# Block of gated convolution, linear recurrent branch, mixing and gated feed-forward

A Trainium2 kernel in Tile, and a series of changes to it. Each change is traced through the code, then its result is given.

The kernel runs a block on 512 tokens: RMS norm, an input projection, a 31-tap convolution branch, a gated linear recurrence, a mixing projection and a gated feed-forward. Activations and weights are split into a high and a low `F32R` part, and a product of two such pairs is as a rule three matmuls accumulated in a PSUM bank. Weight chunks are loaded into four rotating raw tiles and cast into five `hl` tiles; activations share 63 long slots. An opening block under `manual_schedule` normalises four row tiles, transposes them on the PE into `turned` banks, writes them as `h1p`, and starts four early `z` banks, three of them in halves of 256 columns. Engines are ordered by dependencies tracked from the order in which the code issues its accesses.

## The inputs

The reference program's inputs, by name, type and shape:

~~~text
x: float32 [1, 512, 1024]
norm1_g: float32 [1, 1024]
w_in: float32 [1, 1024, 6656]
b_in: float32 [1, 6656]
conv_dw_w: float32 [1, 31, 1024]
conv_dw_b: float32 [1, 1024]
conv_ln_g: float32 [1, 1024]
conv_ln_b: float32 [1, 1024]
conv_w_out: float32 [1, 1024, 1024]
conv_b_out: float32 [1, 1024]
lru_conv_w: float32 [1, 4, 1280]
lru_conv_b: float32 [1, 1280]
lru_wa: float32 [1, 16, 80, 80]
lru_ba: float32 [1, 1280]
lru_wx: float32 [1, 16, 80, 80]
lru_bx: float32 [1, 1280]
lru_lambda: float32 [1, 1280]
lru_w_out: float32 [1, 1280, 1024]
w_mix_out: float32 [1, 1024, 1024]
norm2_g: float32 [1, 1024]
ffn_w1: float32 [1, 1024, 2816]
ffn_w3: float32 [1, 1024, 2816]
ffn_w2: float32 [1, 2816, 1024]
norm_f_g: float32 [1024]
~~~

## The kernel

This version passes the check below. Parts that the changes do not touch are left out, as marked.

~~~python
from contextlib import ExitStack, nullcontext
import concourse.bass as bass
import concourse.tile as tile
from concourse import mybir
from concourse.masks import make_identity
from concourse._compat import with_exitstack
F32 = mybir.dt.float32
F32R = mybir.dt.float32r
AF = mybir.ActivationFunctionType
ALU = mybir.AluOpType
P = 128
T = 512
D = 1024
DC = 1024
DR = 1280
DF = 2816
KC = 31
KL = 4
EPS = 1e-6
LRU_C = 8.0
NH, HB = 16, 80
NT = T // P
ND = D // P
NR = DR // P
NF = DF // P
SLOTS, SHORT = 63, 5
RAW = 4
HL = 5
AHEAD = 4
BEHIND = 5
WARM = 13
PACK = HB // 2
ROWS_G = HB + PACK
MEAN_LAG, LAG = 9, 7
LANE_IN, LANE_OUT, XB_LAG, STEP_ROOM, LOAD_AHEAD, GATE_LAG = 3, 0, 1, 8.3, 2, 2
PIECES = 3
OUT_PIECES = {0: "1", 1: "111", 2: "01", 3: "11", 4: "111", 5: "101", 6: "111", 7: "111", 8: "101", 9: "101", 10: "100"}
SEVEN = (1, 2, 3, 4, 5, 6, 7, 8, 9, 10)
BEGUN, BEGUN_LATER = (1, 2), (3,)
SUMS_AT, SUMS_STEP, SUMS_LAG, STORE_LAG = 3, 3, 2, 2
STORED_LAG = 3
SUMS_DENSE, SUMS_OWN, SUMS_EACH = 22, 40, (56, 68)
F_LATE, F_AT, OUT_MIX, MIX_LATE_LAG, LATE_LAG = 2, 6, 1, 2, 8
OUT_IN = 0
KEPT = {2: 1, 3: 2, 4: 3, 5: 4, 6: 5, 7: 6, 8: 7, 9: 7, 10: 7}
ROWS = [
    ("norm1_g", 8), ("b_in", 52), ("conv_dw_b", 8), ("conv_ln_g", 8), ("conv_ln_b", 8),
    ("conv_b_out", 8), ("lru_conv_b", 10),
    ("lru_lambda", 10), ("norm2_g", 8), ("lru_conv_w", 40),
    ("conv_dw_w", 248),
]
def head_rows(h):
    c0, c1, out = HB * h, HB * h + HB, []
    while c0 < c1:
        n = min(c1, P * (c0 // P + 1)) - c0
        out.append((c0 // P, c0 % P, c0 - HB * h, n))
        c0 += n
    return out
@with_exitstack
def tile_block(ctx, tc, a, out):
    nc = tc.nc
    pool = lambda name, bufs, **k: ctx.enter_context(tc.tile_pool(name=name, bufs=bufs, **k))
    consts = pool("consts", 1)
    raws = pool("raws", RAW)
    hls = pool("hls", HL)
    wsums = pool("wsums", PIECES)
    psum = pool("psum", 6, space=bass.MemoryType.PSUM)
    psum2 = pool("psum2", 2, space=bass.MemoryType.PSUM)
    def tiles(tag, bufs):
        p_ = pool(tag, bufs)
        return lambda name, dtype=F32: p_.tile([P, T], dtype, tag=tag, name=name)
    longt, shortt = tiles("long", SLOTS), tiles("short", SHORT)
    def pairt(name, dtype=F32R):
        return longt(f"{name}h", dtype), longt(f"{name}l", dtype)
    def bank(name):
        return psum.tile([P, T], F32, tag="mm", name=name)
    def bank2(name):
        return psum2.tile([P, T], F32, tag="cv", name=name)
    vec, act, pe, pool_e = nc.vector, nc.scalar, nc.tensor, nc.gpsimd
    newest = {}
    put_off = []
    def sub(eng, o, x, y):
        return eng.tensor_tensor(out=o, in0=x, in1=y, op=ALU.subtract)
    def split_to(h, l, full, eng, copy=act.copy):
        copy(h, full)
        if eng is None:
            put_off.append((l, full, h.bitcast(F32)))
            return h, l
        last = sub(eng, l, full, h.bitcast(F32))
        newest["sub" if eng is pool_e else "low"] = last.ins
        return h, l
    def first_parts(h, l, full):
        for cs in (slice(0, T), slice(T, 2 * T)):
            (pool_e if cs.start else vec).tensor_copy(h[:, cs], full[:, cs])
            newest["sub"] = sub(pool_e, l[:, cs], full[:, cs], h[:, cs].bitcast(F32)).ins
        return h, l
    def copy_halves(h, full):
        act.copy(h[:, :T], full[:, :T])
        act.copy(h[:, T:], full[:, T:])
    def lows_put_off(behind):
        while put_off:
            with tc.issue_after(behind):
                sub(vec, *put_off.pop(0))
    def split(name, full, eng, p_=None, copy=act.copy):
        p_ = p_ or pairt(name)
        return split_to(*p_, full, eng, copy)
    chunks = []
    held = {}
    emitted = [0]
    loaded_raw = {}
    def wchunk(key, src, kt, cols, where="hl", lo=pool_e, after=None):
        chunks.append((key, src, kt, cols, where, lo, after))
    def load_chunk(i):
        key, src, kt, cols = chunks[i][:4]
        raw = raws.tile([P, 1024], F32, tag="raw", name=f"raw_{key}")
        if i == 0:
            for k in range(0, kt, 4):
                nc.sync.dma_start(raw[:, k * cols : (k + 4) * cols].rearrange("p (k n) -> p k n", k=4), src[:, k : k + 4, :])
        elif callable(src):
            src(raw)
        else:
            newest["load"] = newest["any"] = nc.sync.dma_start(raw[:, : kt * cols].rearrange("p (k n) -> p k n", k=kt), src).ins
        loaded_raw[i] = raw
    def emit_chunk():
        key, src, kt, cols, where, lo, after = chunks[emitted[0]]
        if emitted[0] not in loaded_raw:
# ... lines 127 to 131 left out
        if where == "gate":
            hl = hls.tile([P, 2, 1024], F32R, tag="hl", name=f"hl_{key}")
# ... lines 134 to 136 left out
        elif where == "hl":
            hl = hls.tile([P, 2, 1024], F32R, tag="hl", name=f"hl_{key}")
            if emitted[0] == 1:
                h, l = first_parts(hl[:, 0, :n], hl[:, 1, :n], rv)
            else:
                h, l = split_to(hl[:, 0, :n], hl[:, 1, :n], rv, lo, act.copy if emitted[0] > 2 else copy_halves)
            held[key] = (h.rearrange("p (k n) -> p k n", k=kt), l.rearrange("p (k n) -> p k n", k=kt))
        else:
            held[key] = [
                split_to(longt(f"{key}h{i}", F32R), longt(f"{key}l{i}", F32R), rv[:, i * T : (i + 1) * T], lo)
                for i in range(2)
            ]
    def emit_to(n):
        while emitted[0] < min(len(chunks), n):
            emit_chunk()
    def weights(key, ahead=AHEAD):
        i = next(i for i, c in enumerate(chunks) if c[0] == key)
        emit_to(i + 1 + ahead)
        newest["at"] = i
        return held.pop(key)
    w_in = a["w_in"][0].rearrange("(k p) n -> p k n", p=P)
    def w_in_chunk(m):
        wchunk(f"in{m}", w_in[:, :, m * P : (m + 1) * P], ND, P, lo=vec if len(chunks) == 1 else pool_e)
    GLU, RX, RG, GA, GB = 0, 16, 26, 36, 44
    gate_view = lambda v: v.rearrange("p (g e m n) -> p g e m n", g=2, e=2, m=2)
    def gate_chunk(q):
        def load(raw):
            v = gate_view(raw[:, :640])
            for g, name in enumerate(("lru_wa", "lru_wx")):
                w = a[name][0, 2 * q : 2 * q + 2]
                nc.sync.dma_start(v[PACK:ROWS_G, g, :, 0, :], w.rearrange("h r c -> r h c"))
                nc.sync.dma_start(v[:PACK, g].rearrange("p e m n -> p (e m) n"), w.rearrange("h (m r) c -> r (h m) c", m=2))
        def below(rv, h):
            x, y_ = (gate_view(v)[:ROWS_G] for v in (rv, h))
            act.copy(y_[:, :, :, 0, :], x[:, :, :, 0, :])
            sub(pool_e, y_[:, :, :, 1, :], x[:, :, :, 0, :], y_[:, :, :, 0, :].bitcast(F32))
            newest["sub"] = pool_e.tensor_copy(y_[:PACK, :, :, 1, :], x[:PACK, :, :, 1, :]).ins
        wchunk(f"gate{q}", load, 1, 640, where="gate", after=below)
    ORDER = """u0 u1 rx0 rx1 gb0 rx2 u2 gb1 h0 rx3 h1 h2 u3 rx4 h3 u4 h4 gb2 h5 rx5 h6 rg0 rx6 h7 u5 rx7 h8 gb3 rg1 rg2 rx8 h9 h10 rg3 gb4 u6 h11 rx9 h12 u7 h13 gb5 rg4 rg5 rg6 ga0 gb6 h14 ga1 gb7 ga2 rg7 h15 ga3 rg8 ga4 ga5 rg9 ga6 ga7""".split()
    ORDER = [(t.rstrip("0123456789"), int(t.lstrip("abcdefghijklmnopqrstuvwxyz"))) for t in ORDER]
# ... lines 177 to 186 left out
    for j in range(8):
        for hf in range(2):
            wchunk(f"lo{j}_{hf}", lru_out[:, 5 * hf : 5 * hf + 5, j * P : (j + 1) * P], 5, P, lo=vec)
    conv_out = a["conv_w_out"][0].rearrange("(k p) n -> p k n", p=P)
    for j in [0, 4, 1, 5, 2, 6, 3, 7]:
        wchunk(f"co{j}", conv_out[:, :, j * P : (j + 1) * P], ND, P, lo=vec)
    dram = ctx.enter_context(tc.tile_pool(name="dram", bufs=1, space=bass.MemoryType.DRAM))
    IN_PLACE = ("t2", "t1", "t4", "t3")
    class Quartered:
        def __init__(self, name, w, kh, lo, parts=(), step=None, on_pool=(), put_off=()):
            self.name, self.w, self.kh = name, w, kh
            self.step = step or 1
            self.tile = lambda k, i: k + kh * i if self.step == 1 else 2 * k + i
            self.parts = {n: [None] * kh for n in parts}
            self.all_sums = [dram.tile([P, 4, T], F32, tag=f"{name}t_{k}", name=f"{name}t_{k}") for k in range(kh)]
            self.sums = {(n, k): self.all_sums[k][:, i, :] for i, n in enumerate(IN_PLACE) if n not in parts for k in range(kh)}
            self.at = {}
            def quarter(n, k):
                if n[0] == "t":
                    return self.sums[n, k]
                i, h = int(n[1]) - 1, int(n[2]) - 1
                return w[:, self.tile(k, i), h * T : (h + 1) * T]
            def chunk(key, of):
                def load(raw_t):
                    for i, q in enumerate(of):
                        nc.sync.dma_start(raw_t[:, i * T : (i + 1) * T], quarter(*q))
                for i, q in enumerate(of):
                    self.at[q] = (f"{name}{key}", i)
                wchunk(f"{name}{key}", load, len(of), T, lo=None if key in put_off else pool_e if key in on_pool else lo)
            for p_ in (("b11", "t1", "b21"), ("t2", "t3", "b22"), ("t4",)):
                p_ = [n for n in p_ if n not in parts]
# ... lines 218 to 222 left out
        def order(self):
            return [self.tile(k, i) for k in range(self.kh) for i in range(2)]
        def get(self, k, *names, ahead=AHEAD):
            out = []
            for n in names:
                if n in self.parts:
                    out.append(self.parts[n][k])
                    continue
                key, i = self.at[n, k]
                if key not in self.loaded:
                    self.loaded[key] = weights(key, ahead)
                h, l = self.loaded[key]
                out.append((h[:, i, :], l[:, i, :]))
            return out
        loaded = {}
        def make_sums(self, k):
            q = [raws.tile([P, 1024], F32, tag="raw", name=f"{self.name}ws{k}_{i}") for i in range(2)]
            for i, v in enumerate(q):
                nc.sync.dma_start(v, self.w[:, self.tile(k, i), :])
            (q11, q12), (q21, q22) = ((v[:, :T], v[:, T:]) for v in q)
            sub(vec, q22, q22, q12)
            sub(vec, q12, q12, q11)
            vec.tensor_tensor(out=q11, in0=q22, in1=q11, op=ALU.add)
            sub(vec, q21, q21, q11)
            if not self.parts:
                for i, v in enumerate(q):
                    nc.sync.dma_start(self.all_sums[k][:, 2 * i : 2 * i + 2, :], v.rearrange("p (m n) -> p m n", m=2))
                return
            for n, v in (("t1", q12), ("t2", q11), ("t3", q22), ("t4", q21)):
                if n in self.parts:
                    self.parts[n][k] = split(f"{self.name}{n}{k}", v, vec)
                else:
                    nc.sync.dma_start(self.sums[n, k], v)
    mixq = Quartered("mx", a["w_mix_out"][0].rearrange("(k p) n -> p k n", p=P), ND // 2, vec, ("t1", "t4"), put_off=("b22_2",))
    w1 = a["ffn_w1"][0].rearrange("(k p) n -> p k n", p=P)
    w3 = a["ffn_w3"][0].rearrange("(k p) n -> p k n", p=P)
    KF = NF // 2
    f_sums = {k: dram.tile([P, 2, 2, 1024], F32, tag=f"fs{k}", name=f"fs{k}") for k in SEVEN}
    def f_quarter(n, k, w_, c0, c1):
        c, j = 4 * (int(n[1]) - 1), 2 * k + int(n[2]) - 1
        return w_[:, c + c0 : c + c1, j * P : (j + 1) * P]
    WHERE = {
# ... lines 265 to 267 left out
    def f_both(n, k, lo=vec):
        def load(raw_t):
            for i, w_ in enumerate((w1, w3)):
                if n[0] == "b":
                    src = f_quarter(n, k, w_, 0, 4)
                else:
                    c, e, _ = WHERE[n]
                    src = f_sums[k][:, i, int(c[1]), :].rearrange("p (k n) -> p k n", k=4)[:, :, e * P : (e + 1) * P]
                newest["any"] = nc.sync.dma_start(raw_t[:, i * T : (i + 1) * T].rearrange("p (k n) -> p k n", k=4), src).ins
        wchunk(f"f{n}_{k}", load, 8, P, lo=lo)
    def f_chunks(k, some=("b2", "t0", "t1")):
        for n in some:
            for i, w_ in enumerate((w1, w3)):
                if n == "b2":
                    src = w_[:, 4:8, 2 * k * P : 2 * (k + 1) * P]
                else:
                    src = f_sums[k][:, i, int(n[1]), :].rearrange("p (k n) -> p k n", k=4)
                wchunk(f"f{n}{i}_{k}", src, 4, 2 * P, lo=vec)
    def f_piece(k, i, c):
        quarters = (w1, w3)[i].rearrange("p (h n) c -> p n h c", n=2)[:, c, :, 2 * k * P : 2 * (k + 1) * P]
        return f"{k}_{i}_{c}", [quarters], f_sums[k][:, i].rearrange("p m (k c n) -> p c m k n", k=2, c=2)[:, c]
    def o_piece(k, c):
        four = outq.w.rearrange("p (k h) (e n) -> p h k e n", h=2, e=2)
        cs = slice(256 * c, 256 * c + 256)
        return f"o{k}_{c}", [four[:, h, k, :, cs] for h in range(2)], outq.all_sums[k][:, :, cs]
    def piece_load(name, halves, queue=nc.sync):
        raw = wsums.tile([P, 1024], F32, tag="wsum", name=f"fws{name}")
        n = 1024 // len(halves)
        for h, src in enumerate(halves):
            queue.dma_start(raw[:, h * n : h * n + n].rearrange("p (e n) -> p e n", n=256), src)
        return raw
# ... lines 299 to 308 left out
    def piece_store(raw, dest, queue=nc.sync):
        if len(dest.shape) == 4:
            dest = dest.rearrange("p m k n -> p (m k) n")
        return queue.dma_start(dest, raw.rearrange("p (m n) -> p m n", n=256))
# ... lines 313 to 333 left out
                    def stores():
                        with tc.issue_after(newest["load"]):
                            piece_store(raw, dest)
# ... lines 337 to 343 left out
    for k in BEGUN:
        for n in ("b11", "b21"):
            f_both(n, k, pool_e if (n, k) == ("b11", 2) else None if k == BEGUN[0] else vec)
    for k in BEGUN:
        f_both("t4", k, vec if k == BEGUN[0] else pool_e)
    for k in range(KF):
        if k in BEGUN + BEGUN_LATER:
# ... lines 351 to 356 left out
        else:
            for j in (2 * k, 2 * k + 1):
                wchunk(f"f1_{j}", w1[:, :, j * P : (j + 1) * P], ND, P, lo=vec if j else pool_e)
                wchunk(f"f3_{j}", w3[:, :, j * P : (j + 1) * P], ND, P, lo=vec)
            if k + 1 in SEVEN:
                for j in BEGUN_LATER:
# ... lines 363 to 365 left out
    x2_kept = [[dram.tile([P, T], F32, tag=f"x2k{t}{h}", name=f"x2k{t}{h}") for h in range(2)] for t in range(NT)]
    n_rows = sum(n for _, n in ROWS)
    n_first = ROWS[0][1]
    par = consts.tile([P, n_rows], F32, name="par")
    row_at = lambda c: (0, c) if c < n_first else (1 + (c - n_first) // P, (c - n_first) % P)
    at, col, parts = 0, {}, []
    for name, n in ROWS:
# ... lines 373 to 380 left out
        at += n
    rowt = [longt(f"rows{b}") for b in range(row_at(n_rows - 1)[0] + 1)]
    heads_b = longt("rowsh")
    pool_e.memset(heads_b[: 2 * NH, :P], 0.0)
    def load_head_rows():
        for g, name in enumerate(("lru_ba", "lru_bx")):
            nc.sync.dma_start(heads_b[g * NH : (g + 1) * NH, :HB], a[name][0].rearrange("(h p) -> h p", p=HB))
    def load_rows(i, queue=nc.sync):
        lo, m, src = parts[i]
        b, r = row_at(lo)
        queue.dma_start(rowt[b][r : r + m, :P], src)
    x_nat = a["x"].rearrange("b (t p) d -> p (b t) d", p=P)
    wide = [wsums.tile([P, 1024], F32, tag="wsum", name=f"x{t}") for t in range(PIECES)]
    xt = [[w[:, :T], w[:, T:]] for w in wide] + [[longt(f"x{t}{h}") for h in range(2)] for t in range(PIECES, NT)]
    def load_x(t):
        if t < PIECES:
            nc.sync.dma_start(wide[t], x_nat[:, t, :])
            return
        for h in range(2):
            nc.sync.dma_start(xt[t][h], x_nat[:, t, h * T : (h + 1) * T])
    eps_t = consts.tile([P, 1], F32, name="eps_t")
    vec.memset(eps_t, EPS)
    warm = consts.tile([P, 1], F32, name="warm")
    act.activation(warm, eps_t, AF.Sqrt)
    first = [i for i, (lo, _, _) in enumerate(parts) if lo < n_first]
    for i in first:
        load_rows(i, nc.scalar)
    bh = consts.tile([HB, 2 * NH], F32, name="bh")
    ident = consts.tile([P, P], F32, name="ident")
    make_identity(nc, ident)
    ones = consts.tile([P, P], F32, name="ones")
    vec.memset(ones, 1.0)
    onesr = consts.tile([P, P], F32R, name="onesr")
    act.copy(onesr, ones)
    wp = bank2("warm")
    for _ in range(WARM):
        pe.matmul(wp[:, :P], ones, ones, start=True, stop=True)
    load_x(0)
    load_x(1)
    def rows_turned(c0, c1):
        pt = bank2(f"par_ps{c0}")
        for c in range(c0, c1, P):
            m = min(P, c1 - c)
            pe.transpose(pt[:, c - c0 : c - c0 + m], rowt[row_at(c)[0]][:m, :P], ident[:m, :m])
        at = T - 2 * NH
        if c0:
            pe.transpose(pt[:, at:], heads_b[: 2 * NH, :P], ident[: 2 * NH, : 2 * NH])
        (vec.tensor_copy if c0 else act.copy)(par[:, c0:c1], pt[:, : c1 - c0])
        if c0:
            act.activation(bh, pt[:HB, at:], AF.Copy, scale=0.5)
    def pc(name, i):
        return par[:, col[name] + i : col[name] + i + 1]
    def mm3(ps, ws, xs, lo_last=False):
        n = 3 * len(ws)
        i = 0
        three = [((wh, xh), (wh, xl), (wl, xh)) for (wh, wl), (xh, xl) in zip(ws, xs)]
        if lo_last:
            three = [q[:2] for q in three] + [q[2:] for q in three]
        for l, r in (q for qs in three for q in qs):
            pe.matmul(ps, l, r, start=i == 0, stop=i == n - 1)
            i += 1
    def w_tiles(key, kt, ahead=AHEAD):
        h, l = weights(key, ahead)
        return [(h[:, k, :], l[:, k, :]) for k in range(kt)]
    stats = consts.tile([P, 3 * NT, 3], F32, name="stats")
    n_stats = [0]
    def rstd_mean(ss):
        vec.tensor_scalar(out=ss[:, 0:1], in0=ss[:, 0:1], scalar1=1.0 / D, scalar2=EPS, op0=ALU.mult, op1=ALU.add)
    def rstd_begin(half, junk, mean=True):
        i = n_stats[0]
        n_stats[0] += 1
        ss, r = stats[:, i, :2], stats[:, i, 2:3]
        act.activation(junk, half, AF.Square, accum_out=ss[:, 0:1])
        if mean:
            rstd_mean(ss)
        return ss, r
    def rstd_end(begun, half, junk, invert=True):
        ss, r = begun
        act.activation(junk, half, AF.Square, accum_out=ss[:, 1:2])
        newest["root"] = act.activation(r, ss[:, 1:2], AF.Sqrt, scale=1.0 / D, bias=ss[:, 0:1]).ins
        if invert:
            vec.reciprocal(r, r)
        return r
    def rstd_of(halves, junk, between=None):
        begun = rstd_begin(halves[0], junk[0])
        if between:
            between()
        return rstd_end(begun, halves[1], junk[1])
    def turn_half(name, rows, gname, dest, hf, bk, some):
        cs = slice(hf * 256, hf * 256 + 256)
        for c in some:
            ps = bk[c % len(bk)](f"{name}{hf}{c}")
            for t in range(2):
                src = rows[2 * hf + t][c // 4][:, (c % 4) * P : (c % 4 + 1) * P]
                pe.transpose(ps[:, t * P : (t + 1) * P], src, ident)
            g = pc(gname, c)
            h, l = (v[:, cs] for v in dest[c])
            last_h = act.activation(h, ps[:, :256], AF.Copy, scale=g)
            last = vec.scalar_tensor_tensor(out=l, in0=ps[:, :256], scalar=g, in1=h.bitcast(F32), op0=ALU.mult, op1=ALU.subtract)
        return last_h.ins, last.ins
    def spot(c, ps):
        return ((c % 4, c // 4 * 256), ((0, 1, 2, 0, 3, 4, 5, 3)[c], c in (3, 7) and 256))[len(ps) == 6]
    def turn_rows(t, ps, half=None):
        some = (range(ND), (0, 3, 1, 2, 4, 7, 5, 6))[len(ps) == 6]
        for c in some if half is None else some[4 * half : 4 * half + 4]:
            b, at = spot(c, ps)
            at += P * (t % 2)
            pe.transpose(ps[b][:, at : at + P], xt[t][c // 4][:, (c % 4) * P : (c % 4 + 1) * P], ident)
    def turned_parts(hf, ps, some=range(ND)):
        cs = slice(hf * 256, hf * 256 + 256)
        for c in some:
            g = pc("norm1_g", c)
            b, at = spot(c, ps)
            p_ = ps[b][:, at : at + 256]
            h, l = (v[:, cs] for v in h1p[c])
            act.activation(h, p_, AF.Copy, scale=g)
            vec.scalar_tensor_tensor(out=l, in0=p_, scalar=g, in1=h.bitcast(F32), op0=ALU.mult, op1=ALU.subtract)
    def parts_of(pair_tiles, cs=slice(0, T)):
        return [(h[:, cs], l[:, cs]) for h, l in pair_tiles]
    h1p = [pairt(f"h1{c}") for c in range(ND)]
    def half_sum(t):
        i = n_stats[0]
        n_stats[0] += 1
        ss, r = stats[:, i, :2], stats[:, i, 2:3]
        vec.tensor_tensor_reduce(out=shortt(f"n1j{t}1"), in0=xt[t][1], in1=xt[t][1], scale=1.0 / D, scalar=EPS, op0=ALU.mult, op1=ALU.add, accum_out=ss[:, 1:2])
        return ss, r
    def root(t, begun):
        ss, r = begun
        act.activation(shortt(f"n1j{t}0"), xt[t][0], AF.Square, accum_out=ss[:, 0:1])
        act.activation(r, ss[:, 0:1], AF.Sqrt, scale=1.0 / D, bias=ss[:, 1:2])
        return r
    def first_sums(t):
        return root(t, half_sum(t))
    def scale_half(t, h, r, on_act=False):
        if on_act:
            act.activation(xt[t][h], xt[t][h], AF.Copy, scale=r)
        else:
            vec.tensor_scalar(out=xt[t][h], in0=xt[t][h], scalar1=r, scalar2=None, op0=ALU.mult)
    HALVES = [slice(0, 256), slice(256, 512)]
    EARLY = 2
    EARLY_IN = [(GLU + j + 8 * o) for j in range(EARLY) for o in range(2)]
    early = []
    def early_first(between):
        m = EARLY_IN[0]
        early.append((m, w_tiles(f"in{m}", ND, 0), bank(f"z{m}")))
        _, ws, ps = early[0]
        order = [(0, 0), (0, 1), (1, 0), (0, 2), (1, 1), (0, 3), (1, 2), (2, 0), (2, 1), (2, 2), (0, 4), (2, 3), (1, 3), (0, 5)]
        order += [(1, 4), (0, 6), (1, 5), (2, 4), (0, 7), (2, 5), (2, 6), (1, 6), (2, 7), (1, 7)]
        xs = parts_of(h1p, HALVES[0])
        for n, (m, c) in enumerate(order):
            (wh, wl), (xh, xl) = ws[c], xs[c]
            l, r = ((wh, xh), (wh, xl), (wl, xh))[m]
            pe.matmul(ps[:, HALVES[0]], l, r, start=n == 0, stop=n == len(order) - 1)
            if n == 0:
                between()
    def early_mm(i, hf):
        m = EARLY_IN[i]
        if hf == 0:
            early.append((m, w_tiles(f"in{m}", ND, 0), bank(f"z{m}")))
        _, ws, ps = early[i]
        mm3(ps[:, HALVES[hf]], ws, parts_of(h1p, HALVES[hf]), lo_last=hf == 0)
    def early_whole(i):
        m = EARLY_IN[i]
        early.append((m, w_tiles(f"in{m}", ND, 0), bank(f"z{m}")))
        mm3(early[i][2], early[i][1], parts_of(h1p), lo_last=True)
    ET = mybir.EngineType
    with tc.manual_schedule(engines={ET.PE, ET.Activation, ET.DVE, ET.SP, ET.Pool}):
        turned = [(bank if q < 5 else bank2)(f"tx0{q}") for q in range(6)]
        r0 = first_sums(0)
        vec.reciprocal(r0, r0)
        r1 = first_sums(1)
        scale_half(0, 0, r0)
        turn_rows(0, turned, 0)
        scale_half(0, 1, r0, True)
        rows_turned(0, n_first)
        vec.reciprocal(r1, r1)
        scale_half(1, 0, r1)
        turn_rows(1, turned, 0)
        emit_to(1)
        scale_half(1, 1, r1)
        turn_rows(0, turned, 1)
        load_chunk(1)
        load_x(2)
        load_x(3)
        load_chunk(2)
        load_chunk(3)
        turned_parts(0, turned, range(4))
        early_first(lambda: (turn_rows(1, turned, 1), turned_parts(0, turned, range(4, ND))))
        r2 = half_sum(2)
        emit_to(2)
        root(2, r2)
        early_mm(1, 0)
        vec.reciprocal(r2[1], r2[1])
        junk = [shortt(f"n1j3{h}") for h in range(2)]
        r3 = rstd_begin(xt[3][0], junk[0])
        for h in range(2):
            scale_half(2, h, r2[1])
        turned = [(bank2, bank)[q // 2](f"tx1{q}") for q in range(4)]
        turn_rows(2, turned)
        r3 = rstd_end(r3, xt[3][1], junk[1])
        for h in range(2):
            scale_half(3, h, r3)
        emit_to(3)
        load_head_rows()
        for i in range(len(parts)):
            if i not in first:
                load_rows(i)
        turn_rows(3, turned)
        emit_to(4)
        turned_parts(1, turned)
        early_mm(2, 0)
        early_mm(0, 1)
        rows_turned(n_first, n_rows)
        for m, n in ((GLU, 16), (GB, 8)):
            cols = par[:, col["b_in"] + m : col["b_in"] + m + n]
            act.activation(cols, cols, AF.Copy, scale=0.5)
        for i in (1, 2):
            early_mm(i, 1)
        early_whole(3)
    h1 = parts_of(h1p)
    sm = consts.tile([P, 4, NR], F32, name="sm")
    c4, c8 = (consts.tile([P, NR], F32, name=n) for n in ("c4", "c8"))
    def decay_rates():
        lam = par[:, col["lru_lambda"] : col["lru_lambda"] + NR]
        ps = bank("sm")
        neg, ab, inv, po = (ps[:, i * NR : i * NR + NR] for i in range(4))
        lo, e, s, s2 = (sm[:, i, :] for i in range(4))
        vec.tensor_scalar(out=neg, in0=lam, scalar1=-1.0, scalar2=None, op0=ALU.mult)
        vec.tensor_tensor(out=ab, in0=lam, in1=neg, op=ALU.max)
        vec.tensor_scalar(out=lo, in0=neg, scalar1=0.0, scalar2=None, op0=ALU.max)
        act.activation(e, ab, AF.Exp, scale=-1.0)
        act.activation(inv, e, AF.Copy, bias=2.0)
        vec.reciprocal(inv, inv)
        vec.tensor_tensor(out=s, in0=inv, in1=e, op=ALU.mult)
        act.activation(s2, s, AF.Square)
        n_terms = 9
        act.activation(po, s2, AF.Copy, scale=1.0 / (2 * n_terms - 1))
        for k in range(n_terms - 2, 0, -1):
            vec.scalar_tensor_tensor(out=po, in0=po, scalar=1.0 / (2 * k + 1), in1=s2, op0=ALU.add, op1=ALU.mult)
        vec.scalar_tensor_tensor(out=po, in0=po, scalar=1.0, in1=s, op0=ALU.add, op1=ALU.mult)
        vec.scalar_tensor_tensor(out=po, in0=po, scalar=2.0, in1=lo, op0=ALU.mult, op1=ALU.add)
        vec.tensor_scalar(out=c8, in0=po, scalar1=-LRU_C / 2, scalar2=None, op0=ALU.mult)
        vec.tensor_scalar(out=c4, in0=po, scalar1=-LRU_C / 4, scalar2=None, op0=ALU.mult)
    def b_in(m):
        return pc("b_in", m)
    ready = {m: ps for m, _, ps in early}
    def in_mm(m):
        if m in ready:
            return ready.pop(m)
        ws = w_tiles(f"in{m}", ND, 0)
        ps = bank(f"z{m}")
        mm3(ps, ws, h1)
        return ps
# ... lines 634 to 636 left out
    def dw(c, s):
        return pc("conv_dw_w", (KC - 1 - s) * 8 + c)
    def conv_lane(k):
        for c in range(k, 8, 2):
# ... lines 641 to 646 left out
            for s in range(1, KC):
                vec.scalar_tensor_tensor(out=acc[:, s:], in0=u[c][:, : T - s], scalar=dw(c, s), in1=acc[:, s:], op0=ALU.mult, op1=ALU.add)
                yield True
            if len(ended) == 1:
                total.append(longt("lnmt"))
            if ended:
                vec.tensor_tensor(out=total[0], in0=total[0] if len(ended) > 1 else ended[0], in1=acc, op=ALU.add)
            ended.append(u[c])
            yield len(ended) > 1
            for _ in range(LANE_OUT):
                yield False
            act.copy(u[c], acc)
            yield False
    def column_mean(name, tot, scale):
        ps = bank2(f"{name}p")
        for i, v in enumerate(tot):
            pe.matmul(ps, onesr, v, start=i == 0, stop=i == 1)
        act.activation(ps, ps, AF.Copy, scale=scale)
        return ps
    def conv_norm():
        tot = split("lnms", total[0], vec)
        yield True
        for _ in range(MEAN_LAG):
            yield True
        mean = column_mean("lnm", tot, 1.0 / DC)
        yield True
        tot = bank2("lnvt")
        for c in range(8):
            sub(vec, u[c], u[c], mean)
            q = tot if c == 0 else shortt(f"sq{c}")
            act.activation(q, u[c], AF.Square)
            yield True
            if c:
                vec.tensor_tensor(out=tot, in0=tot, in1=q, op=ALU.add)
                yield True
        tot = split("lnvs", tot, vec)
        yield True
        for _ in range(LAG):
            yield True
        rs = column_mean("lnv", tot, 1.0 / DC)
        act.activation(rs, rs, AF.Sqrt, bias=eps_t)
        vec.reciprocal(rs, rs)
        for _ in range(6):
            yield True
        for c in range(8):
            vec.tensor_tensor(out=u[c], in0=u[c], in1=rs, op=ALU.mult)
            yield True
            act.activation(u[c], u[c], AF.Silu, scale=pc("conv_ln_g", c), bias=pc("conv_ln_b", c))
            un.append(split(f"un{c}", u[c], vec))
            yield True
    lanes += [conv_lane(0), conv_lane(1)]
    norm = conv_norm()
    def beside_one():
        for _ in range(4 * len(lanes)):
# ... lines 701 to 704 left out
            if made:
                return True
            if not lanes:
                break
        return not lanes and next(norm, False)
    def run_beside(n):
        for _ in range(n):
            if not beside_one():
                break
            room[0] -= 1
    def later(steps, after=0):
        held_back.append([at_step[0] + after, steps])
# ... lines 717 to 729 left out
    def stt(cost=1, **k):
        room[0] -= cost
        return vec.scalar_tensor_tensor(**k)
    def tt(cost=1, **k):
        room[0] -= cost
        return vec.tensor_tensor(**k)
    def step(base, j):
        ps = in_mm(base + j)
        at_step[0] += 1
        room[0] = min(room[0], 0) + STEP_ROOM
        return ps
    def end_step():
        load_ahead()
        run_due()
        cast_ahead()
        run_beside(int(max(room[0], 0)))
    def move(f, *args):
        f(*args)
        yield 0
    def glu(j, pv, pg):
        act.activation(pv, pv, AF.Identity, scale=0.5, bias=b_in(GLU + j))
        sg = shortt(f"sg{j}")
        act.activation(sg, pg, AF.Tanh, scale=0.5, bias=b_in(GLU + 8 + j))
        yield 0
        uj = longt(f"u{j}")
        stt(out=uj, in0=sg, scalar=1.0, in1=pv, op0=ALU.add, op1=ALU.mult)
        u.append(uj)
# ... lines 757 to 796 left out
    def heads(h, banks):
        for g, ps in enumerate(banks):
            t = longt(f"tg{h}_{g}")
            act.activation(t[:HB], ps[:HB], AF.Tanh, scale=0.5, bias=bh[:, g * NH + h : g * NH + h + 1])
            later(move(turn_back, h, g, t), 1)
            yield 0
    def turn_back(h, g, t):
        for tl, r, o, n in head_rows(h):
            if (tl, g) not in turned_back:
                turned_back[tl, g] = longt(f"th{tl}_{g}")
            nc.sync.dma_start(turned_back[tl, g][r : r + n, :], t[o : o + n, :])
            rows_back[tl] = rows_back.get(tl, 0) + n
            if rows_back[tl] == 2 * P:
                later(gates(tl), GATE_LAG)
# ... lines 811 to 822 left out
    def gates(j):
        th, i_ = (turned_back.pop((j, g)) for g in range(2))
        r_ = bank(f"gr{j}")
        A = longt(f"ea{j}")
# ... lines 827 to 839 left out
    def cast_ahead():
        to = min(newest["at"] + AHEAD, emitted[0] + 2)
        emit_to(to)
    def load_ahead():
        at = newest["at"] + AHEAD
        for i in range(at, at + LOAD_AHEAD):
            if i < len(chunks) and i not in loaded_raw and i >= emitted[0]:
                load_chunk(i)
# ... lines 848 to 861 left out
    def sig(base, j, ps, dest, name):
        dest[j] = longt(f"{name}{j}")
        act.activation(dest[j], ps, AF.Sigmoid, bias=b_in(base + j))
        yield 0
    def half_sig(j, ps):
        sgb[j] = longt(f"sgb{j}")
        act.activation(sgb[j], ps, AF.Tanh, scale=0.5, bias=b_in(GB + j))
        yield 0
# ... lines 870 to 928 left out
    LO, HI = HALVES
    class Sevenfold:
        def __init__(self, q, lag=0, behind=False):
            self.lag, self.kept, self.behind = lag, 0, behind
            self.q, self.uv, self.ops, self.waiting = q, [], [], []
            self.name, self.kh = q.name, q.kh
        def tile(self, j, make):
            k, i = (j % self.kh, j // self.kh) if self.q.step == 1 else divmod(j, 2)
            if i == 0:
                self.uv.append((longt(f"{self.name}u{k}"), longt(f"{self.name}v{k}")))
            for dst, cs in zip(self.uv[k], HALVES):
                make(cs, dst[:, HALVES[i]])
            if i:
                self.waiting.append((k, *self.uv[k]))
                self.release(self.kept)
        def release(self, keep=0):
            while len(self.waiting) > keep:
                self.pair(*self.waiting.pop(0))
        def pair(self, k, ua, va):
# ... lines 948 to 957 left out
            self.ops.append((u_, sp, e, va))
        def product(self, banks, i, x_, w_, start, stop, again=False, cs=slice(0, T)):
            (xh, xl), (wh, wl) = x_, w_
            ts = slice(i * P, (i + 1) * P)
            for n, (l_, r_) in enumerate(((xh, wh), (xh, wl), (xl, wh))):
                pe.matmul(banks[i][:, cs], l_[:, ts], r_[:, cs], start=start and n == 0, stop=stop and n == 2, skip_group_check=again)
        def run(self, sums, begun, end):
# ... lines 965 to 968 left out
            def split_late():
                k = len(late)
                if k < kh:
                    late.append((split(f"{n}eb{k}", self.ops[k][2], vec), split(f"{n}vb{k}", self.ops[k][3], vec)))
# ... lines 973 to 989 left out
            def second(k, wb22, wt2, wt3):
                e, va = late[k]
                todo = [(r7, quarter(e, HI), wt3), (r1, quarter(va, LO), wt2), (r2, quarter(e, LO), wb22)]
                ends = k == kh - 1
                order = [(r, i) for i in range(2) for r in (1, 2)] + [(0, 0), (0, 1)] if ends else [(r, i) for r in range(3) for i in range(2)]
                for r, i in order:
                    self.product(todo[r][0], i, *todo[r][1:], r != 1 and k == 0, ends, r == 1)
            def third(i, ks, closing=kh - 1, cs=slice(0, T), banks=None, opening=None):
                for k in ks:
                    self.product(banks or r1, i, quarter(late[k][1], HI), *get(k, "t4"), k == opening, k == closing, not banks, cs)
# ... lines 1000 to 1012 left out
    for n, j in enumerate(mixq.order()):
# ... lines 1014 to 1018 left out
        m7.tile(j, lambda cs, dst: add(dst, o[:, cs], yb[j][:, cs]))
# ... lines 1020 to 1033 left out
    f_full = []
    def full(dst, c, cs):
        newest["full"] = pool_e.tensor_tensor(out=dst, in0=h2p[c][0][:, cs].bitcast(F32), in1=h2p[c][1][:, cs].bitcast(F32), op=ALU.add).ins
    def mix_end(second, plus, r1, r2, r7, third):
        made = []
        def store():
            with tc.issue_after(newest["any"]):
                piece_store(*made.pop(0))
# ... lines 1042 to 1047 left out
        def scale(t, i, r):
            newest["scaled"] = vec.tensor_scalar(out=sc[t][i], in0=x2[t][i], scalar1=r, scalar2=None, op0=ALU.mult).ins
        def scaled(t, h, some=(0, 1)):
            r = rstd_end(begun[t], x2[t][h], sc[t][h])
            for i in range(2):
                if i in some:
                    scale(t, i, r)
                nc.sync.dma_start(x2_kept[t][i][:, :], x2[t][i])
            return r
# ... lines 1057 to 1096 left out
    def due_sums():
        while sums_due:
            with tc.issue_after(newest["now"]), tc.issue_after(newest["low"]):
                piece_sums(*sums_due.pop(), vec)
# ... lines 1101 to 1114 left out
    def ffn_out(j, p1, p3):
        s_ = shortt(f"si{j}")
        act.activation(s_, p1, AF.Silu)
        def make(cs, dst):
            newest["now"] = vec.tensor_tensor(out=dst, in0=s_[:, cs], in1=p3[:, cs], op=ALU.mult).ins
        o7.tile(j, make)
# ... lines 1121 to 1124 left out
    def f_inputs():
        for k in range(4):
# ... lines 1127 to 1136 left out
            for n, p_, cs in (("s1", s12, LO), ("s2", s12, HI), ("s3", s34, LO), ("s4", s34, HI)):
                f_in[n].append(tuple(v[:, cs] for v in p_))
    def f_product(k, got, ps, x_, w_, again=False, ahead=AHEAD, between=None):
        both = w_ == "b11" or k in BEGUN + BEGUN_LATER and w_ not in ("t2", "t1")
        n, e, first = WHERE.get(w_, (None,) * 3)
# ... lines 1142 to 1162 left out
    def out_of(c, dst):
        act.activation(c[:, LO], c[:, LO], AF.Silu)
        newest["now"] = vec.tensor_tensor(out=dst, in0=c[:, LO], in1=c[:, HI], op=ALU.mult).ins
    class Seven:
        def __init__(self, k):
            self.k, self.got, self.c21 = k, {}, None
            self.uv = longt(f"ou{k}"), longt(f"ov{k}")
        def half(self, bank_2=bank2, between=None, **kw):
            k = self.k
            self.r1, self.r2 = bank(f"fr1_{k}"), bank_2(f"fr2_{k}")
            f_product(k, self.got, self.r1, "a11", "b11", **kw)
            if not between:
                self.copy()
            f_product(k, self.got, self.r2, "a12", "b21", between=between, **kw)
        def copy(self):
            self.c11 = shortt(f"c11_{self.k}")
            act.copy(self.c11, self.r1)
        def first(self):
            add(self.c11, self.r2, self.c11)
            out_of(self.c11, self.uv[0][:, LO])
        def fourth(self, c):
            if c == 0:
                self.t4, self.r4 = weights(f"ft4_{self.k}", 0), bank(f"fr4_{self.k}")
            xh, xl = f_in["a22"][c]
            for i in range(2):
                h, l = (v[:, 4 * i + c, :] for v in self.t4)
                for m, (lw, rx_) in enumerate(((h, xh), (h, xl), (l, xh))):
                    pe.matmul(self.r4[:, HALVES[i]], lw, rx_, start=not (i or c or m), stop=bool(i and c == 3 and m == 2), skip_group_check=True)
        def fourth_end(self):
            self.c21 = longt(f"c21_{self.k}")
            act.copy(self.c21, self.r4)
# ... lines 1194 to 1296 left out
    def finish(t):
        o = [shortt(f"of{t}{i}") for i in range(2)]
        def scaled(i):
            vec.tensor_tensor(out=o[i], in0=x2[t][i], in1=gf[i], op=ALU.mult)
        def between():
            for i in range(2):
                scaled(i)
# ... lines 1304 to 1308 left out
    def finish_both(plus, r1, third, ks):
        split = ks[-2]
        to = lambda cs, b_: add(x2[3][0][:, cs], b_[:, cs], x2[3][0][:, cs])
        with tc.manual_schedule(engines={ET.PE, ET.Activation, ET.DVE, ET.SP}):
# ... lines 1313 to 1345 left out
            nc.scalar.dma_start(o_nat[:, 3, T:], o[3][1])
    def out_end(second, plus, r1, r2, r7, third):
        kh, hold = outq.kh, 5
        second()
# ... lines 1350 to 1365 left out
_INS = [
# ... lines 1367 to 1371 left out
_OUTS = [((1, T, D), "float32")]
def kernel(**inputs):
# ... lines 1374 to 1380 left out
    for name in _INS:
        arr = _np.ascontiguousarray(inputs[name])
        arrays[f"in_{name}_dram"] = arr
        args[name] = nc.dram_tensor(f"in_{name}_dram", arr.shape, _mybir.dt.from_np(arr.dtype), kind="ExternalInput").ap()
    outs = [
        nc.dram_tensor(f"out_{i}_dram", shape, _mybir.dt.from_np(_np.dtype(dtype)), kind="ExternalOutput").ap()
# ... lines 1387 to 1393 left out
~~~

## The check

Each version is built for the chip and then run in the instruction-level simulator with its race detector on. The run must end, and the outputs must be finite and agree with the reference within bounds. A version can fail by a data race (a PSUM bank conflict among them), a semaphore race, a deadlock, NaN or inf, wrong values, a read of memory that it has not written, or a refusal by the build. The simulator fills memory that was never written with NaN and refuses most reads of bytes that still belong to an earlier tile. Tile gives a tile its slot at its first write; tiles of one tag take their slots in the order in which the code first writes them, while other ready work may be reordered; a deadlock over slots is found when the kernel is built.

## Change 1, to the kernel above

~~~diff
--- before.py
+++ after.py
@@ -28,7 +28,7 @@
 HL = 5
 AHEAD = 4
 BEHIND = 5
-WARM = 13
+WARM = 8
 PACK = HB // 2
 ROWS_G = HB + PACK
 MEAN_LAG, LAG = 9, 7
@@ -89,14 +89,18 @@
         last = sub(eng, l, full, h.bitcast(F32))
         newest["sub" if eng is pool_e else "low"] = last.ins
         return h, l
+    first_steps = []
     def first_parts(h, l, full):
-        for cs in (slice(0, T), slice(T, 2 * T)):
-            (pool_e if cs.start else vec).tensor_copy(h[:, cs], full[:, cs])
+        def cast(cs):
+            vec.tensor_copy(h[:, cs], full[:, cs])
+        def low(cs):
             newest["sub"] = sub(pool_e, l[:, cs], full[:, cs], h[:, cs].bitcast(F32)).ins
+        for f in (cast, low):
+            first_steps.append([lambda f=f, cs=cs: f(cs) for cs in (slice(0, T), slice(T, 2 * T))])
         return h, l
     def copy_halves(h, full):
         act.copy(h[:, :T], full[:, :T])
-        act.copy(h[:, T:], full[:, T:])
+        pool_e.tensor_copy(h[:, T:], full[:, T:])
     def lows_put_off(behind):
         while put_off:
             with tc.issue_after(behind):
@@ -486,7 +490,7 @@
             b, at = spot(c, ps)
             at += P * (t % 2)
             pe.transpose(ps[b][:, at : at + P], xt[t][c // 4][:, (c % 4) * P : (c % 4 + 1) * P], ident)
-    def turned_parts(hf, ps, some=range(ND)):
+    def turned_parts(hf, ps, some=range(ND), between={}):
         cs = slice(hf * 256, hf * 256 + 256)
         for c in some:
             g = pc("norm1_g", c)
@@ -495,6 +499,19 @@
             h, l = (v[:, cs] for v in h1p[c])
             act.activation(h, p_, AF.Copy, scale=g)
             vec.scalar_tensor_tensor(out=l, in0=p_, scalar=g, in1=h.bitcast(F32), op0=ALU.mult, op1=ALU.subtract)
+            for f in between.get(c, ()):
+                f()
+    def norm_sum(c):
+        h, l = (v[:, HALVES[0]].bitcast(F32) for v in h1p[c])
+        hn = shortt(f"hn{c}")[:, HALVES[0]]
+        vec.tensor_tensor(out=hn, in0=h, in1=l, op=ALU.add)
+        return hn
+    def norm_scale(c, hn, by):
+        vec.tensor_tensor(out=hn, in0=hn, in1=by, op=ALU.mult)
+        act.copy(h1p[c][0][:, HALVES[0]], hn)
+    def norm_low(c, hn):
+        h, l = (v[:, HALVES[0]] for v in h1p[c])
+        sub(pool_e if c % 2 else vec, l, hn, h.bitcast(F32))
     def parts_of(pair_tiles, cs=slice(0, T)):
         return [(h[:, cs], l[:, cs]) for h, l in pair_tiles]
     h1p = [pairt(f"h1{c}") for c in range(ND)]
@@ -520,25 +537,26 @@
     EARLY = 2
     EARLY_IN = [(GLU + j + 8 * o) for j in range(EARLY) for o in range(2)]
     early = []
-    def early_first(between):
+    def early_first():
         m = EARLY_IN[0]
         early.append((m, w_tiles(f"in{m}", ND, 0), bank(f"z{m}")))
         _, ws, ps = early[0]
-        order = [(0, 0), (0, 1), (1, 0), (0, 2), (1, 1), (0, 3), (1, 2), (2, 0), (2, 1), (2, 2), (0, 4), (2, 3), (1, 3), (0, 5)]
-        order += [(1, 4), (0, 6), (1, 5), (2, 4), (0, 7), (2, 5), (2, 6), (1, 6), (2, 7), (1, 7)]
+        order = [(0, 0), (0, 1), (0, 2), (1, 0), (0, 3), (1, 1), (0, 4), (0, 5), (2, 0), (1, 2), (2, 1), (0, 6), (2, 2), (1, 3)]
+        order += [(0, 7), (2, 3), (1, 4), (1, 5), (2, 4), (2, 5), (1, 6), (2, 6), (2, 7), (1, 7)]
         xs = parts_of(h1p, HALVES[0])
         for n, (m, c) in enumerate(order):
             (wh, wl), (xh, xl) = ws[c], xs[c]
             l, r = ((wh, xh), (wh, xl), (wl, xh))[m]
             pe.matmul(ps[:, HALVES[0]], l, r, start=n == 0, stop=n == len(order) - 1)
-            if n == 0:
-                between()
     def early_mm(i, hf):
         m = EARLY_IN[i]
         if hf == 0:
             early.append((m, w_tiles(f"in{m}", ND, 0), bank(f"z{m}")))
         _, ws, ps = early[i]
         mm3(ps[:, HALVES[hf]], ws, parts_of(h1p, HALVES[hf]), lo_last=hf == 0)
+    def early_scaled(i, by):
+        z = early[i][2][:, HALVES[0]]
+        vec.tensor_tensor(out=z, in0=z, in1=by, op=ALU.mult)
     def early_whole(i):
         m = EARLY_IN[i]
         early.append((m, w_tiles(f"in{m}", ND, 0), bank(f"z{m}")))
@@ -548,29 +566,27 @@
         turned = [(bank if q < 5 else bank2)(f"tx0{q}") for q in range(6)]
         r0 = first_sums(0)
         vec.reciprocal(r0, r0)
-        r1 = first_sums(1)
-        scale_half(0, 0, r0)
-        turn_rows(0, turned, 0)
-        scale_half(0, 1, r0, True)
+        turn_rows(0, turned)
         rows_turned(0, n_first)
-        vec.reciprocal(r1, r1)
-        scale_half(1, 0, r1)
-        turn_rows(1, turned, 0)
+        s1 = half_sum(1)
+        turn_rows(1, turned)
         emit_to(1)
-        scale_half(1, 1, r1)
-        turn_rows(0, turned, 1)
+        casts, lows = first_steps
+        casts[0]()
+        lows[0]()
         load_chunk(1)
         load_x(2)
         load_x(3)
         load_chunk(2)
         load_chunk(3)
-        turned_parts(0, turned, range(4))
-        early_first(lambda: (turn_rows(1, turned, 1), turned_parts(0, turned, range(4, ND))))
+        turned_parts(0, turned, between={0: (casts[1], lows[1])})
+        early_first()
+        emit_to(2)
+        r1 = root(1, s1)
         r2 = half_sum(2)
-        emit_to(2)
         root(2, r2)
+        vec.reciprocal(r2[1], r2[1])
         early_mm(1, 0)
-        vec.reciprocal(r2[1], r2[1])
         junk = [shortt(f"n1j3{h}") for h in range(2)]
         r3 = rstd_begin(xt[3][0], junk[0])
         for h in range(2):
@@ -580,7 +596,10 @@
         r3 = rstd_end(r3, xt[3][1], junk[1])
         for h in range(2):
             scale_half(3, h, r3)
-        emit_to(3)
+        vec.reciprocal(r1, r1)
+        spread = longt("rspread")
+        for t, r in enumerate((r0, r1)):
+            vec.tensor_scalar(out=spread[:, t * P : (t + 1) * P], in0=ones, scalar1=r, scalar2=None, op0=ALU.mult)
         load_head_rows()
         for i in range(len(parts)):
             if i not in first:
~~~

The first two row tiles are transposed unscaled, `first_parts` becomes deferred steps, `copy_halves` casts its second half on `pool_e`, scaling helpers and `spread` are added, the matmul order changes and `WARM` drops to 8. Two things are to be checked: whether `r0` and `r1` reach every product taken from the first 256 columns of `h1p`, and whether both halves of the first chunk are complete before `early_first` reads them.

`turn_rows(0, turned)` and `turn_rows(1, turned)` now transpose `xt[0]` and `xt[1]` with no `scale_half` on either, and `turned_parts(0, ...)` multiplies only by `norm1_g`. Columns 0 to 255 of each `h1p[c]` hold the gain times the raw input. Apart from their own reciprocals, `r0` and `r1` are read only to write `spread`. `spread`, `norm_sum`, `norm_scale`, `norm_low` and `early_scaled` are names that the diff introduces, and no added line reads or calls them. `early_first`, `early_mm(1, 0)`, `early_mm(2, 0)`, `early_whole(3)` and each `in_mm` that is not served from `ready`, through `h1 = parts_of(h1p)`, take these columns, so the inverse root reaches none of the products taken from them.

`casts[0]()` and `lows[0]()` follow `emit_to(1)`. The entry `between={0: (casts[1], lows[1])}` runs the other two inside `turned_parts`, after chunk 0. Each cast precedes its low part and all four precede `early_first()`, so both weight halves are complete.

Only the numbers break. Tokens 256 to 511 are scaled by `scale_half(2, ...)` and `scale_half(3, ...)`, while tokens 0 to 255 enter the projections unnormalised, and their output rows are wrong.

Verdict: it gives wrong values.

Result: the version gave wrong values.

~~~text
output 0 (1, 512, 1024): relative error 2.923e-02 (under 2e-2 is asked for); farthest at (0, 220, 155): -26.182628631591797 for -32.23874282836914
~~~

## Change 2, to the kernel above

~~~diff
--- before.py
+++ after.py
@@ -89,14 +89,18 @@
         last = sub(eng, l, full, h.bitcast(F32))
         newest["sub" if eng is pool_e else "low"] = last.ins
         return h, l
+    first_steps = []
     def first_parts(h, l, full):
-        for cs in (slice(0, T), slice(T, 2 * T)):
-            (pool_e if cs.start else vec).tensor_copy(h[:, cs], full[:, cs])
+        def cast(cs):
+            vec.tensor_copy(h[:, cs], full[:, cs])
+        def low(cs):
             newest["sub"] = sub(pool_e, l[:, cs], full[:, cs], h[:, cs].bitcast(F32)).ins
+        for f in (cast, low):
+            first_steps.append([lambda f=f, cs=cs: f(cs) for cs in (slice(0, T), slice(T, 2 * T))])
         return h, l
     def copy_halves(h, full):
         act.copy(h[:, :T], full[:, :T])
-        act.copy(h[:, T:], full[:, T:])
+        pool_e.tensor_copy(h[:, T:], full[:, T:])
     def lows_put_off(behind):
         while put_off:
             with tc.issue_after(behind):
@@ -486,7 +490,7 @@
             b, at = spot(c, ps)
             at += P * (t % 2)
             pe.transpose(ps[b][:, at : at + P], xt[t][c // 4][:, (c % 4) * P : (c % 4 + 1) * P], ident)
-    def turned_parts(hf, ps, some=range(ND)):
+    def turned_parts(hf, ps, some=range(ND), between={}):
         cs = slice(hf * 256, hf * 256 + 256)
         for c in some:
             g = pc("norm1_g", c)
@@ -495,6 +499,19 @@
             h, l = (v[:, cs] for v in h1p[c])
             act.activation(h, p_, AF.Copy, scale=g)
             vec.scalar_tensor_tensor(out=l, in0=p_, scalar=g, in1=h.bitcast(F32), op0=ALU.mult, op1=ALU.subtract)
+            for f in between.get(c, ()):
+                f()
+    def norm_sum(c):
+        h, l = (v[:, HALVES[0]].bitcast(F32) for v in h1p[c])
+        hn = shortt(f"hn{c}")[:, HALVES[0]]
+        vec.tensor_tensor(out=hn, in0=h, in1=l, op=ALU.add)
+        return hn
+    def norm_scale(c, hn, by):
+        vec.tensor_tensor(out=hn, in0=hn, in1=by, op=ALU.mult)
+        act.copy(h1p[c][0][:, HALVES[0]], hn)
+    def norm_low(c, hn):
+        h, l = (v[:, HALVES[0]] for v in h1p[c])
+        sub(vec, l, hn, h.bitcast(F32))
     def parts_of(pair_tiles, cs=slice(0, T)):
         return [(h[:, cs], l[:, cs]) for h, l in pair_tiles]
     h1p = [pairt(f"h1{c}") for c in range(ND)]
@@ -520,25 +537,26 @@
     EARLY = 2
     EARLY_IN = [(GLU + j + 8 * o) for j in range(EARLY) for o in range(2)]
     early = []
-    def early_first(between):
+    def early_first():
         m = EARLY_IN[0]
         early.append((m, w_tiles(f"in{m}", ND, 0), bank(f"z{m}")))
         _, ws, ps = early[0]
-        order = [(0, 0), (0, 1), (1, 0), (0, 2), (1, 1), (0, 3), (1, 2), (2, 0), (2, 1), (2, 2), (0, 4), (2, 3), (1, 3), (0, 5)]
-        order += [(1, 4), (0, 6), (1, 5), (2, 4), (0, 7), (2, 5), (2, 6), (1, 6), (2, 7), (1, 7)]
+        order = [(0, 0), (0, 1), (0, 2), (1, 0), (0, 3), (1, 1), (0, 4), (0, 5), (2, 0), (1, 2), (2, 1), (0, 6), (2, 2), (1, 3)]
+        order += [(0, 7), (2, 3), (1, 4), (1, 5), (2, 4), (2, 5), (1, 6), (2, 6), (2, 7), (1, 7)]
         xs = parts_of(h1p, HALVES[0])
         for n, (m, c) in enumerate(order):
             (wh, wl), (xh, xl) = ws[c], xs[c]
             l, r = ((wh, xh), (wh, xl), (wl, xh))[m]
             pe.matmul(ps[:, HALVES[0]], l, r, start=n == 0, stop=n == len(order) - 1)
-            if n == 0:
-                between()
     def early_mm(i, hf):
         m = EARLY_IN[i]
         if hf == 0:
             early.append((m, w_tiles(f"in{m}", ND, 0), bank(f"z{m}")))
         _, ws, ps = early[i]
         mm3(ps[:, HALVES[hf]], ws, parts_of(h1p, HALVES[hf]), lo_last=hf == 0)
+    def early_scaled(i, by):
+        z = early[i][2][:, HALVES[0]]
+        vec.tensor_tensor(out=z, in0=z, in1=by, op=ALU.mult)
     def early_whole(i):
         m = EARLY_IN[i]
         early.append((m, w_tiles(f"in{m}", ND, 0), bank(f"z{m}")))
@@ -548,29 +566,28 @@
         turned = [(bank if q < 5 else bank2)(f"tx0{q}") for q in range(6)]
         r0 = first_sums(0)
         vec.reciprocal(r0, r0)
-        r1 = first_sums(1)
-        scale_half(0, 0, r0)
-        turn_rows(0, turned, 0)
-        scale_half(0, 1, r0, True)
+        turn_rows(0, turned)
         rows_turned(0, n_first)
-        vec.reciprocal(r1, r1)
-        scale_half(1, 0, r1)
-        turn_rows(1, turned, 0)
+        s1 = half_sum(1)
+        turn_rows(1, turned)
         emit_to(1)
-        scale_half(1, 1, r1)
-        turn_rows(0, turned, 1)
+        casts, lows = first_steps
+        casts[0]()
+        lows[0]()
+        lows[1]()
         load_chunk(1)
         load_x(2)
         load_x(3)
         load_chunk(2)
         load_chunk(3)
-        turned_parts(0, turned, range(4))
-        early_first(lambda: (turn_rows(1, turned, 1), turned_parts(0, turned, range(4, ND))))
+        turned_parts(0, turned, between={0: casts[1:]})
+        early_first()
+        emit_to(2)
+        r1 = root(1, s1)
         r2 = half_sum(2)
-        emit_to(2)
         root(2, r2)
+        vec.reciprocal(r2[1], r2[1])
         early_mm(1, 0)
-        vec.reciprocal(r2[1], r2[1])
         junk = [shortt(f"n1j3{h}") for h in range(2)]
         r3 = rstd_begin(xt[3][0], junk[0])
         for h in range(2):
@@ -580,22 +597,42 @@
         r3 = rstd_end(r3, xt[3][1], junk[1])
         for h in range(2):
             scale_half(3, h, r3)
-        emit_to(3)
+        vec.reciprocal(r1, r1)
+        spread = longt("rspread")
+        for t, r in enumerate((r0, r1)):
+            vec.tensor_scalar(out=spread[:, t * P : (t + 1) * P], in0=ones, scalar1=r, scalar2=None, op0=ALU.mult)
         load_head_rows()
         for i in range(len(parts)):
             if i not in first:
                 load_rows(i)
+        emit_to(3)
         turn_rows(3, turned)
-        emit_to(4)
+        rp = bank("rp")
+        for t in range(2):
+            pe.transpose(rp[:, t * P : (t + 1) * P], spread[:, t * P : (t + 1) * P], ident)
         turned_parts(1, turned)
         early_mm(2, 0)
+        by = longt("by")[:, HALVES[0]]
+        act.copy(by, rp[:, HALVES[0]])
+        emit_to(4)
         early_mm(0, 1)
+        hn = {}
+        for c in range(ND + 1):
+            if c < ND:
+                hn[c] = norm_sum(c)
+                norm_scale(c, hn[c], by)
+            if c:
+                norm_low(c - 1, hn[c - 1])
+            if c == 4:
+                early_scaled(0, by)
+        early_mm(1, 1)
         rows_turned(n_first, n_rows)
         for m, n in ((GLU, 16), (GB, 8)):
             cols = par[:, col["b_in"] + m : col["b_in"] + m + n]
             act.activation(cols, cols, AF.Copy, scale=0.5)
-        for i in (1, 2):
-            early_mm(i, 1)
+        early_scaled(1, by)
+        early_mm(2, 1)
+        early_scaled(2, by)
         early_whole(3)
     h1 = parts_of(h1p)
     sm = consts.tile([P, 4, NR], F32, name="sm")
~~~

The first two row tiles are transposed unscaled; `r0` and `r1`, spread into `by`, later scale the early banks and the first half of `h1p`, while `first_parts` becomes deferred steps. Two things are to be checked: whether each half of `h` is written by its `casts` step before its `lows` step reads it, and whether `norm_scale` overwrites `h1p` only after the unscaled products have read it.

`first_parts` now issues nothing itself and stores two `casts` and two `lows`. After `emit_to(1)`, `casts[0]()` writes columns 0 to 511 of the high part and `lows[0]()` reads those columns. `lows[1]()` follows at once, and on `pool_e` it reads `h[:, cs]` for columns 512 to 1023. Their only writer is `casts[1]`, which `between={0: casts[1:]}` runs inside the later `turned_parts`. Dependencies follow the order of issue, so the cast is held behind this read, and nothing holds the read for the cast.

This is the first chunk emitted, so its `hl` tile is the first of `hls` and those columns were never written. The subtraction reads unwritten memory. On a chip it would leave a wrong `l` for the weight blocks `k` = 4 to 7.

`norm_scale` stands in a loop after `early_first()`, `early_mm(1, 0)` and `early_mm(2, 0)`, the three unscaled readers of columns 0 to 255. The `early_mm(i, 1)` calls read `HALVES[1]` only, and `early_whole(3)` follows the loop. That place is in order; the run already stops at `lows[1]()`.

Verdict: it reads memory that it has not written, or goes out of bounds.

Result: the version read memory that it had not written, or went out of bounds.

~~~text
RuntimeError: Attempt to read data for sbuf tensor hl_in0_213 (id: 45) accessed memory that's uninitialized
~~~

## Change 3, to the kernel above

~~~diff
--- before.py
+++ after.py
@@ -524,8 +524,8 @@
         m = EARLY_IN[0]
         early.append((m, w_tiles(f"in{m}", ND, 0), bank(f"z{m}")))
         _, ws, ps = early[0]
-        order = [(0, 0), (0, 1), (1, 0), (0, 2), (1, 1), (0, 3), (1, 2), (2, 0), (2, 1), (2, 2), (0, 4), (2, 3), (1, 3), (0, 5)]
-        order += [(1, 4), (0, 6), (1, 5), (2, 4), (0, 7), (2, 5), (2, 6), (1, 6), (2, 7), (1, 7)]
+        order = [(0, 0), (0, 1), (0, 2), (1, 0), (0, 3), (1, 1), (0, 4), (0, 5), (2, 0), (1, 2), (2, 1), (0, 6), (2, 2), (1, 3)]
+        order += [(0, 7), (2, 3), (1, 4), (1, 5), (2, 4), (2, 5), (1, 6), (2, 6), (2, 7), (1, 7)]
         xs = parts_of(h1p, HALVES[0])
         for n, (m, c) in enumerate(order):
             (wh, wl), (xh, xl) = ws[c], xs[c]
~~~

The list `order` in `early_first`, which sets the sequence of the 24 matmuls accumulated into the first half of the first `z` bank, is rearranged. Two things are to be checked: whether the new list names each pair of product and chunk exactly once, and whether every part of `h1p` is written by `turned_parts` before the matmul that reads it.

The new list has 14 entries in its first line and 10 in its second. Product 0 stands there with chunks 0 to 7, product 1 with chunks 0 to 7 and product 2 with chunks 0 to 7, once each, which makes 24 distinct pairs. `start` comes from `n == 0` and `stop` from `n == len(order) - 1`, so the flags follow the position and not the pair. All 24 matmuls write the same 256 columns. By the page "PSUM — Partial Sum Buffer" of the Trainium skill, the first overwrites and the others add where the bit is set, so the same terms are summed in another order.

`turned_parts(0, turned, range(4))` stands before `early_first` and writes parts 0 to 3. Entry 0 is `(0, 0)` and needs part 0. `between()` follows it directly and issues `turned_parts(0, turned, range(4, ND))`, ahead of entry 1. The first entry with a part above 3 is `(0, 4)`, entry 6. The transposes in `between()` write into `turned`, which is five `mm` banks and one `cv` bank, while `z` is the sixth `mm` bank, so the open group is untouched.

Verdict: it passes the check.

Result: the version passed the check.

## Change 4, to the kernel above

~~~diff
--- before.py
+++ after.py
@@ -580,7 +580,10 @@
         r3 = rstd_end(r3, xt[3][1], junk[1])
         for h in range(2):
             scale_half(3, h, r3)
-        emit_to(3)
+        vec.reciprocal(r1, r1)
+        spread = longt("rspread")
+        for t, r in enumerate((r0, r1)):
+            vec.tensor_scalar(out=spread[:, t * P : (t + 1) * P], in0=ones, scalar1=r, scalar2=None, op0=ALU.mult)
         load_head_rows()
         for i in range(len(parts)):
             if i not in first:
~~~

The `emit_to(3)` call is replaced by a further `vec.reciprocal(r1, r1)` and by two writes that spread `r0` and `r1` over a new long tile, `spread`. Two things are to be checked: whether the third weight chunk is still emitted before `early_mm(2, 0)` needs it, and whether no later result depends on `r1` or on the slot that `spread` takes.

`emit_to(4)` still stands before `early_mm(2, 0)`. `emit_to` loops `while emitted[0] < min(len(chunks), n)` and `emit_to(2)` left the count at two, so this call now emits the third and fourth chunks. Their data was requested by `load_chunk(2)` and `load_chunk(3)`, which with chunks 0 and 1 fill four raw tiles, equal to `RAW = 4`. What lies between the old place and the new one is row loads on the sync queue and `turn_rows(3, turned)` on the PE, and neither reads a weight chunk. The chunk is there in time.

This `r1` feeds `scale_half(1, 0, r1)` and `scale_half(1, 1, r1)`, both issued before the second reciprocal turns it back into the root; after that only `spread` reads it. `n_stats[0]` rises at each use, so later statistics have other columns of `stats`.

The long tiles of this block are 16 of `h1p`, five of `rowt`, `heads_b` and two of `xt[3]`, which is 24, and `spread` makes 25 of 63. Nothing reads `spread`, so its release waits only for its two writes and the slot returns.

Verdict: it passes the check.

Result: the version passed the check.

## Change 5, to the kernel above

~~~diff
--- before.py
+++ after.py
@@ -96,7 +96,7 @@
         return h, l
     def copy_halves(h, full):
         act.copy(h[:, :T], full[:, :T])
-        act.copy(h[:, T:], full[:, T:])
+        pool_e.tensor_copy(h[:, T:], full[:, T:])
     def lows_put_off(behind):
         while put_off:
             with tc.issue_after(behind):
~~~

In `copy_halves` the copy of the second half of `full` into `h` moves from the Scalar engine to `pool_e`. Two things are to be checked: whether `pool_e.tensor_copy` into `h` gives a high part that, with `l`, still sums to `full`, and whether both halves of `h` are complete before the subtraction in `split_to` and the matmuls read them.

`split_to` calls `copy(h, full)` and then `sub(eng, l, full, h.bitcast(F32))`. The subtraction reads the bits that the copy left in `h`, so what the cast to `F32R` dropped in a column becomes `l` in that column, whichever engine made the copy. `full` views a raw tile and `h` lies in an `hl` tile. Both are in SBUF, and the page "GPSIMD Engine Reference" of the Trainium skill denies that engine PSUM but lists `tensor_copy` among its operations; `first_parts` already makes such a copy on `pool_e`. The Scalar engine writes columns 0 to 511 and `pool_e` writes 512 to 1023, with no gap and no overlap, so high and low part still sum to `full` as they did before.

The subtraction covers all 1024 columns of `h`. It therefore carries a tracked dependency on both copies and waits for the completion of each. The matmuls take `h` and `l` from `held[key]`, so they depend on both copies and on the subtraction. The raw tile is released only after every accessor, the Pool copy included. That copy needs the loaded chunk, one of the five `hl` slots and its turn behind earlier Pool work, such as that of `first_parts` on the chunk before. It waits for neither the other copy nor the subtraction, so no circle of waits arises.

Verdict: it passes the check.

Result: the version passed the check.
